# A change to a kernel

A Trainium2 kernel in Tile for eight cores. Each change is traced through the code before it is run; then its result is given, and at the end why.

## The inputs

From the reference program:

~~~python
D_MODEL = 1024
BATCH = 1
SEQ = 256
DEPTH = 2
N_GROUPS = 8
GROUP_DIM = D_MODEL // 16
MIX_W = N_GROUPS * GROUP_DIM
CONF_WIDTH = 31
LRU_CONV_WIDTH = 4
LRU_C = 8.0
SHORT_CONV_WIDTH = 3
MOBA_BLOCK = 256
MOBA_TOPK = 3
MOBA_QCHUNK = 32
ROPE_THETA = 10000.0
FFN_DIM = 2816
N_EXPERTS = 8
TOP_K = 2
EXPERT_DIM = 3584
EXPERT_ROWS = 256
EPS = 1e-6
N_EVEN = (DEPTH + 1) // 2
N_ODD = DEPTH // 2
kernel_name = "hybrid_conformer_rglru_shortconv_moba_moe"
F32 = jnp.float32
~~~

The reference program's inputs, by name, type and shape, before any split over the cores:

~~~text
x: bfloat16 [1, 256, 1024]
c: bfloat16 [1, 1024]
e_ada_w: bfloat16 [1, 1024, 6144]
e_ada_b: bfloat16 [1, 6144]
e_norm_mix: bfloat16 [1, 1024]
e_norm_ffn: bfloat16 [1, 1024]
e_w_in: bfloat16 [1, 1024, 2048]
e_conv_a_w: bfloat16 [1, 31, 512]
e_conv_a_b: bfloat16 [1, 512]
e_ln_a_g: bfloat16 [1, 512]
e_ln_a_b: bfloat16 [1, 512]
e_conv_b_w: bfloat16 [1, 4, 512]
e_conv_b_b: bfloat16 [1, 512]
e_lru_wa: bfloat16 [1, 8, 64, 64]
e_lru_ba: bfloat16 [1, 512]
e_lru_wx: bfloat16 [1, 8, 64, 64]
e_lru_bx: bfloat16 [1, 512]
e_lru_lambda: bfloat16 [1, 512]
e_w_out: bfloat16 [1, 1024, 1024]
e_ffn_wg: bfloat16 [1, 1024, 2816]
e_ffn_wu: bfloat16 [1, 1024, 2816]
e_ffn_wd: bfloat16 [1, 2816, 1024]
o_ada_w: bfloat16 [1, 1024, 6144]
o_ada_b: bfloat16 [1, 6144]
o_norm_mix: bfloat16 [1, 1024]
o_norm_ffn: bfloat16 [1, 1024]
o_w_in: bfloat16 [1, 1024, 3072]
o_conv_c_w: bfloat16 [1, 3, 512]
o_q_norm: bfloat16 [1, 64]
o_k_norm: bfloat16 [1, 64]
o_w_out: bfloat16 [1, 1024, 1024]
o_router_w: bfloat16 [1, 1024, 8]
o_router_b: bfloat16 [1, 8]
o_moe_wg: bfloat16 [1, 8, 1024, 3584]
o_moe_wu: bfloat16 [1, 8, 1024, 3584]
o_moe_wd: bfloat16 [1, 8, 3584, 1024]
~~~

## The kernel

This version passes the check below. Parts that the changes do not touch are left out, as marked.

~~~python
import numpy as np
import ml_dtypes
import concourse.bass as bass
from concourse import mybir
BF = mybir.dt.bfloat16
F32 = mybir.dt.float32
ALU = mybir.AluOpType
AF = mybir.ActivationFunctionType
AX = mybir.AxisListType
A8 = ("core_a", "core_b", "hbm")
G8 = [list(range(8))]
EPS = 1e-6
def input_shard_spec():
    return {
        "e_conv_a_w": (None, None, A8),
        "e_conv_a_b": (None, A8),
        "e_ln_a_g": (None, A8),
        "e_ln_a_b": (None, A8),
        "e_conv_b_w": (None, None, A8),
        "e_conv_b_b": (None, A8),
        "e_lru_wa": (None, A8, None, None),
        "e_lru_ba": (None, A8),
# ... lines 23 to 35 left out
HF = mybir.dt.float16
I32 = mybir.dt.int32
LNSET = "natural_log_exp_and_others"
EXSET = "exp_and_others"
ET = mybir.EngineType
# ... lines 41 to 60 left out
def kernel(tc, ins, outs):
# ... lines 62 to 69 left out
    V = nc.vector
    S = nc.scalar
    mm = nc.tensor.matmul
    with ExitStack() as st:
        P = st.enter_context(tc.sbuf_pool(name="sb", bufs=1))
        W = st.enter_context(tc.sbuf_pool(name="wk", bufs=2))
        RING = st.enter_context(tc.sbuf_pool(name="ring", bufs=6))
        PSA = st.enter_context(tc.psum_pool(name="psa", bufs=4))
        PSB = st.enter_context(tc.psum_pool(name="psb", bufs=4))
        PH = [None]
        phst = [None]
        def phase(name):
            if phst[0] is not None:
                phst[0].close()
            phst[0] = ExitStack()
            if name:
                PH[0] = phst[0].enter_context(tc.sbuf_pool(name=name, bufs=1, reuse_waits="tile"))
        st.callback(lambda: phase(None))
        st.enter_context(tc.manual_schedule(engines={ET.PE, ET.DVE, ET.Activation, ET.SP}))
        def pt(shape, dt, name):
            return P.tile(shape, dt, name=name)
        def pl(shape, dt, name, tag=None):
            return PH[0].tile(shape, dt, name=name, tag=tag or name)
        def pa(name, dt=F32):
            return PSA.tile([128, 512], dt, name=name, tag="a")
        def pb(name, dt=F32):
            return PSB.tile([128, 512], dt, name=name, tag="b")
        def stt(o, a, s, b, op0, op1, **kw):
            return V.scalar_tensor_tensor(out=o, in0=a, scalar=s, in1=b, op0=op0, op1=op1, **kw)
        def ts(o, a, s1, s2, op0, op1=None):
            if op1 is None:
                V.tensor_scalar(out=o, in0=a, scalar1=s1, scalar2=None, op0=op0)
            else:
                V.tensor_scalar(out=o, in0=a, scalar1=s1, scalar2=s2, op0=op0, op1=op1)
        def tt(o, a, b, op):
            V.tensor_tensor(out=o, in0=a, in1=b, op=op)
        def sigmul2(o, t, x):
            return stt(o, t, 1.0, x, ALU.add, ALU.mult)
        def bcast_ag(dst, src, pat="R p f -> S p R f"):
            with tc.collective(replica_groups=G8, shared_outs=[dst], sems=1) as cc:
                inc = cc.remote_dma_broadcast_einops(dst, src, remote_sem=cc.sems[0], repeat=pat)
                cc.wait_inc(cc.sems[0], inc, acquire=[dst])
        def a2a(dst, src):
            with tc.collective(replica_groups=G8, shared_outs=[dst], sems=1) as cc:
                inc = cc.remote_dma_broadcast_einops(dst, src, remote_sem=cc.sems[0], rearrange="R p S f -> S p R f")
                cc.wait_inc(cc.sems[0], inc, acquire=[dst])
# ... lines 116 to 118 left out
        def ld(out_, in_, kb):
            todo.append((out_, in_, kb))
        def after_(a, b):
            tc.add_manual_dep(
                a.ins,
                b.ins.name,
                mybir.DependencyInfo(mybir.DependencyClass.Sync, mybir.DependencyReason.DATA),
                reason="stream order",
            )
        def pump(kb, after=None, limit=1400):
            sent = 0
            while todo and sent < kb:
                out_, in_, n = todo.pop(0)
                ins_ = nc.sync.dma_start(out=out_, in_=in_)
                if after is not None and sent == 0:
                    after_(ins_, after)
                sent += n
                tot = n
                for old, okb in reversed(stream):
                    tot += okb
                    if tot > limit:
                        after_(ins_, old)
                        break
                stream.append((ins_, n))
# ... lines 143 to 148 left out
        CB = pt([128, 192], BF, "CB")
        CL = pt([128, 768], BF, "CL")
        CF = pt([128, 256], F32, "CF")
# ... lines 152 to 161 left out
        adat = RING.tile([128, 24 * 512], BF, name="adat", tag="ring")
        L0 = RING.tile([128, 24 * 512], BF, name="L0", tag="ring")
# ... lines 164 to 174 left out
        def fcols(f):
            return slice(f, 256, 2) if f < 2 else slice(256, 352)
# ... lines 177 to 218 left out
        owin = pt([128, 8, 6, 64], BF, "owin")
# ... lines 220 to 229 left out
        def moe_chunk(j):
            t = RING.tile([128, 24 * 512], BF, name=f"moe{j}", tag="ring")
            v = t[:].rearrange("p (a f) -> p a f", a=24)
            w = t[:, 8192:12288].rearrange("p (a f) -> p a f", a=4)
            for o, m in ((0, mg), (8, mu)):
                for i in range(8):
                    ld(v[:, o + i, :], m[:, i, j * 512 : (j + 1) * 512], 128)
            for i in range(4):
                for h in range(2):
                    ld(w[:, i, h * 512 : h * 512 + 512], md[:, j * 4 + i, h * 512 : h * 512 + 512], 128)
            moe.append((v, w))
# ... lines 241 to 243 left out
        ident = CB[:, 0:128]
# ... lines 245 to 249 left out
        identf = identf_t[:]
        def warm(o, n):
            for _ in range(n):
                mm(o, ident, wz[:], start=True, stop=True)
# ... lines 254 to 257 left out
        YA = pl([128, 272], HF, "YA")
        V.memset(YA[:], 0.0)
        YB = pl([128, 259], HF, "YB")
# ... lines 261 to 266 left out
        V.reciprocal(out=cT[:, 0, :], in_=cT[:, 0, :])
# ... lines 268 to 279 left out
        def ada_mm(a, n, name):
            p = pa(name)
            for j in range(n):
                for k in range(8):
                    mm(p[:, j : j + 1], a[:, k, j * 128 : (j + 1) * 128], cab[:, k : k + 1], start=k == 0, stop=k == 7)
            return p
        def ada_ag(p, n, bias, name):
            m = pt([128, n], F32, f"{name}m")
            mi = V.tensor_tensor(out=m[:], in0=p[:, 0:n], in1=bias, op=ALU.add)
            if name == "ma":
                pump(2976, mi)
            rcv = pt([128, 8, n], F32, f"{name}r")
            bcast_ag(rcv[:], m[:])
            return rcv[:].rearrange("p r n -> p (r n)")
        def mod_A(sc, g, name):
            a = pt([128, 8], F32, name)
            stt(a[:], sc, 1.0, g, ALU.add, ALU.mult)
            return a[:]
        pm = ada_mm(ada[0], 2, "ma")
        p = pa("pkAT")
        mm(p[:, 0:18], pkA[:], ident[0:18, 0:18], start=True, stop=True)
        KA = pt([128, 18], F32, "KA")
        V.tensor_copy(out=KA[:], in_=p[:, 0:18])
        p = pa("pkWT")
        mm(p[:, 0:20], pkW[:], ident[0:20, 0:20], start=True, stop=True)
        KW = pt([128, 20], F32, "KW")
        M0 = ada_ag(pm, 2, KA[:, 16:18], "ma")
        q = nc.gpsimd
        q.dma_start(out=lw[64:128, 0, 64:128], in_=ins["e_lru_wa"][0, 0])
        q.dma_start(out=lw[64:128, 1, 64:128], in_=ins["e_lru_wx"][0, 0])
# ... lines 310 to 323 left out
        q.dma_start(out=rb[:], in_=ins["o_router_b"][:, :])
        xT = [pb(f"xT{i}") for i in range(4)]
        for c in range(8):
            for h in range(2):
                o = (c % 2) * 256 + h * 128
                mm(xT[c // 2][:, o : o + 128], xt[:, h, c * 128 : (c + 1) * 128], dr[:, h, :], start=True, stop=True)
        V.tensor_copy(out=KW[:], in_=p[:, 0:20])
        dgB = pl([128, 4, 128], BF, "dgB")
        tt(
            dgB[64:128],
            ident[64:128].unsqueeze(1).to_broadcast([64, 4, 128]),
            KW[64:128, 16:20].unsqueeze(2).to_broadcast([64, 4, 128]),
            ALU.mult,
        )
        dgA = pl([128, 16, 64], BF, "dgA")
        tt(
            dgA[:],
            half2.unsqueeze(1).to_broadcast([128, 16, 64]),
            KW[:, 0:16].unsqueeze(2).to_broadcast([128, 16, 64]),
            ALU.mult,
        )
        plam = pa("plam")
        mm(plam[:, 0:1], pkL[:], ident[0:1, 0:1], start=True, stop=True)
        lam = plam[64:128, 0:1]
        l1 = pt([128, 4], F32, "l1")
        nl = l1[64:128]
        S.activation(nl[:, 0:1], lam, AF.Abs)
        S.activation(nl[:, 1:2], nl[:, 0:1], AF.Exp, scale=-1.0)
        S.activation(nl[:, 2:3], nl[:, 1:2], AF.Ln, bias=1.0)
        S.preload_act_table_set(EXSET)
        u1 = pa("u1")
        u0 = pa("u0")
        warm(u1[:], 4)
        A00 = mod_A(M0[:, 8:16], KA[:, 8:16], "A00")
        hT = pl([128, 8, 256], HF, "hT")
        for c in range(8):
            src = xT[c // 2][:, (c % 2) * 256 : (c % 2) * 256 + 256]
            if (c // 2) % 2 == 0:
                ts(hT[:, c, :], src, A00[:, c : c + 1], M0[:, c : c + 1], ALU.mult, ALU.add)
            else:
                S.activation(hT[:, c, :], src, AF.Identity, bias=M0[:, c : c + 1], scale=A00[:, c : c + 1])
        for k in range(8):
            for gt, u in ((1, u1), (0, u0)):
                mm(u[:, 0:256], win[:, k, gt, :, :].rearrange("p a b -> p (a b)"), hT[:, k, :], start=k == 0, stop=k == 7)
        p = pa("pkBT")
        mm(p[:, 0:3], pkB[:], ident[0:3, 0:3], start=True, stop=True)
        K2 = pt([128, 3], F32, "K2")
        xbp = pb("xbp")
        warm(xbp[:], 2)
        tg = pl([64, 256], F32, "tg")
        S.activation(tg[:], u1[0:64, 0:256], AF.Tanh, scale=0.5)
        V.tensor_copy(out=YB[64:128, 3:259], in_=u0[64:128, 0:256])
        ya = pl([64, 256], HF, "ya")
        sigmul2(ya[:], tg[:], u0[0:64, 0:256])
        S.activation(YA[64:128, 14:270], ya[:], AF.Copy)
        V.tensor_copy(out=YA[0:64, 30:272], in_=ya[:, 0:242])
        for k in range(4):
# ... lines 381 to 383 left out
        V.tensor_copy(out=K2[:], in_=p[:, 0:3])
        hb = pt([128, 2], F32, "hb")
        L4 = pt([128, 2], F32, "L4")
        stt(nl[:, 3:4], lam, 0.0, nl[:, 2:3], ALU.min, ALU.subtract)
        ts(L4[64:128, 0:1], nl[:, 3:4], 4.0, None, ALU.mult)
        ts(L4[64:128, 1:2], nl[:, 3:4], -4.0, None, ALU.mult)
        ts(xb[64:128, :], xbp[64:128, 0:256], K2[64:128, 0:1], None, ALU.add)
        gr = pb("gr")
        cv = pb("cv")
        for k in range(16):
            if k == 5:
                mm(gr[:, 0:256], lw[64:128, 0, :], xb[64:128, :], start=True, stop=True)
                mm(gr[:, 256:512], lw[64:128, 1, :], xb[64:128, :], start=True, stop=True)
            mm(cv[0:64, 0:256], dgA[:, k, :], YA[:, k : k + 256], start=k == 0, stop=k == 15)
        ts(hb[:], K2[:, 1:3], 0.5, None, ALU.mult)
        lr = pl([128, 6, 256], F32, "lr")
        L = lambda i: lr[64:128, i, :]
        S.activation(L(0), gr[64:128, 0:256], AF.Tanh, scale=0.5, bias=hb[64:128, 0:1])
        S.activation(L(3), L(0), AF.Tanh, scale=L4[64:128, 1:2], bias=L4[64:128, 1:2])
        S.activation(L(1), gr[64:128, 256:512], AF.Tanh, scale=0.5, bias=hb[64:128, 1:2])
        bg = pl([128, 4, 256], F32, "bg", "xt")
        B = lambda i: bg[64:128, i, :]
        S.activation(B(0), u1[64:128, 0:256], AF.Copy)
        ts(L(3), L(3), 1e-18, None, ALU.max)
        tt(B(1), B(0), B(0), ALU.mult)
        ts(B(1), B(1), 0.044715 * 0.7978845608028654, 0.7978845608028654, ALU.mult, ALU.add)
        tt(B(1), B(1), B(0), ALU.mult)
        S.activation(B(2), B(1), AF.Tanh)
        ts(yc[:], cv[0:64, 0:256], K2[0:64, 0:1], None, ALU.add)
        sq = pl([64, 256], BF, "sq")
        S.activation(sq[:], cv[0:64, 0:256], AF.Square, bias=K2[0:64, 0:1])
        stp = pa("stp")
        for i, y_ in enumerate((yc, sq)):
            for h in range(2):
                mm(stp[:, 2 * i + h : 2 * i + h + 1], y_[:, h * 128 : (h + 1) * 128], onesb[0:64, 0:1], start=True, stop=True)
        stm = pl([128, 4], F32, "stm")
        pump(2468, V.tensor_copy(out=stm[:], in_=stp[:, 0:4]))
        sta = pl([128, 8, 4], F32, "sta")
        bcast_ag(sta[:], stm[:])
        pm = ada_mm(ada[1], 4, "mb")
        p = pa("pkCT")
        mm(p[:, 0:34], pkC[:], ident[0:34, 0:34], start=True, stop=True)
        KC = pt([128, 34], F32, "KC")
        V.tensor_copy(out=KC[:], in_=p[:, 0:34])
        warm(p[:], 7)
        M1 = ada_ag(pm, 4, KC[:, 0:4], "mb")
        S.preload_act_table_set(LNSET)
        S.activation(L(4), L(3), AF.Ln, scale=2.0)
        S.activation(L(3), L(3), AF.Ln, bias=1.0)
        S.activation(L(2), L(0), AF.Exp, scale=L4[64:128, 0:1], bias=L4[64:128, 0:1])
        sigmul2(L(5), L(1), xb[64:128, :])
        sigmul2(B(3), B(2), B(0))
        tt(L(4), L(4), L(3), ALU.subtract)
        S.activation(L(4), L(4), AF.Exp, scale=0.5)
        tt(L(5), L(5), L(4), ALU.mult)
        lst = pl([128, 4, 2], F32, "lst")
        lsum = pl([128, 4], F32, "lsum")
        V.tensor_reduce(out=lsum[:], in_=sta[:].rearrange("p r s -> p s r"), axis=AX.X, op=ALU.add)
        stt(lst[:, 0, :], lsum[:, 0:2], 1.0 / 262144, lsum[:, 0:2], ALU.mult, ALU.mult)
        stt(lst[:, 1, :], lsum[:, 2:4], 1.0 / 512, lst[:, 0, :], ALU.mult, ALU.subtract)
        ts(lst[:, 1, :], lst[:, 1, :], 0.0, None, ALU.max)
        S.activation(lst[:, 2, :], lst[:, 1, :], AF.Ln, bias=epst[:])
        rn = pl([128, 2, 2], HF, "rn")
        S.activation(rn[:, 0, :], lst[:, 2, :], AF.Exp, scale=-0.5)
        S.preload_act_table_set(EXSET)
        stt(rn[:, 1, :], lsum[:, 0:2], -1.0 / 512, rn[:, 0, :], ALU.mult, ALU.mult)
        V.tensor_tensor_scan(out=L(0), data0=L(2), data1=L(5), initial=0.0, op0=ALU.mult, op1=ALU.add)
        def own(M, name):
            k = M.shape[1] // 8
            t = pt([128, k], F32, name)
            V.tensor_copy(out=t[:].unsqueeze(2), in_=M.rearrange("p (s c) -> p s c", c=8)[:, :, bass.ds(pid, 1)])
            return t
        def fbias(ks):
            for k in ks:
                for wi, w_ in enumerate((wg, wu)):
                    mm(fbp[wi][0:1, 0:352], H01[:, k : k + 1], w_[:, k, :], start=k == 0, stop=k == 7)
        H01 = pt([128, 8], HF, "H01")
        V.tensor_copy(out=H01[:], in_=M1[:, 8:16])
        fbp = [pa("fbp0"), pa("fbp1")]
        fbias(range(1))
        lnb = pa("lnb")
        for i in range(2):
            for h in range(2):
                mm(
                    lnb[0:64, i * 256 + h * 128 : i * 256 + (h + 1) * 128],
                    rn[:, i, h : h + 1].to_broadcast([128, 64]),
                    ident,
                    start=True,
                    stop=True,
                )
        xres = pt([128, 256], F32, "xres")
        p = pa("xown")
        for h in range(2):
            mm(p[:, h * 128 : (h + 1) * 128], xo[:, h, :], ident, start=True, stop=True)
        xown = p
        fbias(range(1, 8))
        ymix = pl([128, 256], HF, "ymix")
        ln = pl([64, 4, 256], F32, "ln", "hT")
        tt(ln[:, 2, :], yc[:], lnb[0:64, 0:256], ALU.mult)
        tt(ln[:, 2, :], ln[:, 2, :], lnb[0:64, 256:512], ALU.add)
        S.activation(ln[:, 3, :], ln[:, 2, :], AF.Tanh, scale=hb[0:64, 0:1], bias=hb[0:64, 1:2])
        ts(ln[:, 1, :], ln[:, 2, :], hb[0:64, 0:1], hb[0:64, 1:2], ALU.mult, ALU.add)
        stt(ymix[64:128, :], L(0), 0.25, B(3), ALU.mult, ALU.mult)
        pump(768, sigmul2(ymix[0:64, :], ln[:, 3, :], ln[:, 1, :]))
        def pre_scale(G, sc, gain, idx):
            a = pt([128, 2], F32, f"pa{idx}")
            stt(a[:, 0:1], sc, 1.0, gain, ALU.add, ALU.mult)
            tt(a[:, 1:2], a[:, 0:1], G, ALU.mult)
            xA = P.tile([128, 256], F32, name=f"xA{idx}", tag="xA")
            ts(xA[:], xres[:], a[:, 0:1], None, ALU.mult)
            return a, xA, G
        def send_x(po, pre, idx, offpath=None):
            a, xA, G = pre
            snd = P.tile([128, 256], HF, name=f"sx{idx}", tag="sx")
            stt(snd[:], po, a[:, 1:2], xA[:], ALU.mult, ALU.add)
            ha = P.tile([128, 8, 256], HF, name=f"ha{idx}", tag="ha")
            sta = P.tile([128, 8, 2], F32, name=f"sta{idx}", tag="sta")
            stm = P.tile([128, 2], F32, name=f"stm{idx}", tag="stm")
            sq = P.tile([128, 256], BF, name=f"sq{idx}", tag="sqx")
            with tc.collective(replica_groups=G8, shared_outs=[ha[:], sta[:]], sems=2) as cc:
                i0 = cc.remote_dma_broadcast_einops(ha[:], snd[:], remote_sem=cc.sems[0], repeat="R p f -> S p R f")
                stt(xres[:], po, G, xres[:], ALU.mult, ALU.add)
                pp = pa(f"nrm{idx}")
                S.activation(sq[:], xres[:], AF.Square)
                for h in range(2):
                    mm(pp[:, h : h + 1], sq[:, h * 128 : (h + 1) * 128], onesb[:, 0:1], start=True, stop=True)
                pump((2400, 4700, 99999)[idx], V.tensor_copy(out=stm[:], in_=pp[:, 0:2]))
                i1 = cc.remote_dma_broadcast_einops(sta[:], stm[:], remote_sem=cc.sems[1], repeat="R p f -> S p R f")
                cc.wait_inc(cc.sems[0], i0, acquire=[ha[:]])
                cc.wait_inc(cc.sems[1], i1, acquire=[sta[:]])
            return ha, sta
        def rstd(sta, idx, dt=F32):
            ls = P.tile([128, 2], F32, name=f"ls{idx}", tag="ls")
            V.tensor_reduce(out=ls[:], in_=sta[:].rearrange("p r s -> p s r"), axis=AX.X, op=ALU.add)
            r_ = P.tile([128, 2], F32, name=f"rst{idx}", tag="rst")
            S.activation(ls[:], ls[:], AF.Ln, scale=1.0 / 1024, bias=epst[:])
            S.activation(r_[:], ls[:], AF.Exp, scale=-0.5)
            return r_
        def rstd_rows(r_, idx):
            rh = P.tile([128, 2], HF, name=f"rh{idx}", tag="rh")
            V.tensor_copy(out=rh[:], in_=r_[:])
            R = pa(f"R{idx}")
            for h in range(2):
                mm(R[:, h * 128 : (h + 1) * 128], rh[:, h : h + 1].to_broadcast([128, 128]), ident, start=True, stop=True)
            Rs = P.tile([128, 256], F32, name=f"Rs{idx}", tag="Rs")
            S.activation(Rs[:], R[:, 0:256], AF.Copy)
            return Rs
        def gather_y(y, name):
            ya_ = P.tile([128, 8, 256], HF, name=f"{name}y", tag="rcv")
            bcast_ag(ya_[:], y[:])
            return ya_
        yall = gather_y(ymix, "l0")
        fbr = pl([1, 2, 352], F32, "fbr", "xb2")
        V.tensor_copy(out=xres[:], in_=xown[:, 0:256])
        O1 = own(M1, "O1")
        KO = own(KC[:, 10:34], "KO")
        pre = pre_scale(O1[:, 0:1], O1[:, 2:3], KO[:, 0:1], 0)
        for wi in range(2):
            S.activation(fbr[:, wi, :], fbp[wi][0:1, 0:352], AF.Copy)
        S.preload_act_table_set(LNSET)
        V.tensor_copy(out=identf, in_=ident)
        po = pb("po0")
        fbt = pa("fbt")
        K3 = pt([64, 3], F32, "K3")
        gq = pt([128, 2, 64], F32, "gq")
        CS = pt([128, 2, 2, 2, 64], F32, "CS")
        p = pa("pk3T")
        mm(p[0:64, 0:3], pk3[:], ident[0:3, 0:3], start=True, stop=True)
        V.tensor_copy(out=K3[:], in_=p[0:64, 0:3])
        p = pa("qkg")
        mm(p[:, 0:128], onesb[0:1, :], qkr[:], start=True, stop=True)
        ts(gq[:, 0, :], p[:, 0:64], 0.125, None, ALU.mult)
        V.tensor_copy(out=gq[:, 1, :], in_=p[:, 64:128])
        for f in range(3):
            n = 128 if f < 2 else 96
            for wi in range(2):
                mm(fbt[0:n, 2 * f + wi : 2 * f + wi + 1], fbr[:, wi, fcols(f)], identf[0:1, 0:1], start=True, stop=True)
        fb = pt([128, 3, 2], F32, "fb")
        fbh = pt([128, 3, 2], F32, "fbh")
        for f in range(3):
            n = 128 if f < 2 else 96
            V.tensor_copy(out=fb[0:n, f], in_=fbt[0:n, 2 * f : 2 * f + 2])
            ts(fbh[0:n, f], fbt[0:n, 2 * f : 2 * f + 2], 0.5, None, ALU.mult)
        for h in range(2):
            for a in range(2):
                tt(CS[:, h, a, 0, :], rope_t[:, h, 0, :], gq[:, a, :], ALU.mult)
                tt(CS[:, h, a, 1, 0:32], rope_t[:, h, 1, 0:32], gq[:, a, 32:64], ALU.mult)
                tt(CS[:, h, a, 1, 32:64], rope_t[:, h, 1, 32:64], gq[:, a, 0:32], ALU.mult)
        warm(po[:], 2)
        for r in range(8):
            mm(po[:, 0:256], wout[:, r, :], yall[:, r, :], start=r == 0, stop=r == 7)
        ha, sta = send_x(po[:, 0:256], pre, 0)
        R = rstd(sta, 0)
        warm(po[:], 5)
        S.preload_act_table_set(EXSET)
        phase("phB")
        act = pl([128, 3, 256], HF, "act")
        mcm = pt([128, 6], F32, "mcm")
        mcr = pt([128, 8, 6], F32, "mcr")
        acts = [pl([128, 8, 256], HF, f"acts{f}") for f in range(3)]
        with tc.collective(replica_groups=G8, shared_outs=[a[:] for a in acts] + [mcr[:]], sems=4) as cc:
            incs = []
            Rs = None
            def finish_act(f, n, g_, t_):
                stt(g_[0:n, 1], g_[0:n, 1], fb[0:n, f, 1:2], g_[0:n, 0], ALU.add, ALU.mult)
                si = sigmul2(act[0:n, f, :], t_[0:n], g_[0:n, 1])
                if f == 2:
                    pump(1100, si)
                incs.append(cc.remote_dma_broadcast_einops(acts[f][0:n], act[0:n, f, :], remote_sem=cc.sems[f], repeat="R p f -> S p R f"))
            late = None
            for f in range(3):
                n = 128 if f < 2 else 96
                gu = pb(f"gu{f}")
                for wi, w_ in enumerate((wg, wu)):
                    for k in range(8):
                        mm(gu[0:n, wi * 256 : wi * 256 + 256], w_[:, k, fcols(f)], ha[:, k, :], start=k == 0, stop=k == 7)
                    if f == 0 and wi == 0:
                        Rs = rstd_rows(R, 0)
                g_ = pl([128, 2, 256], F32, f"fg{f}")
                for wi in range(2):
                    tt(g_[0:n, wi], gu[0:n, wi * 256 : wi * 256 + 256], Rs[0:n], ALU.mult)
                if late:
                    finish_act(*late)
                t_ = W.tile([128, 256], F32, name=f"ft{f}", tag="ft")
                S.activation(t_[0:n], g_[0:n, 0], AF.Tanh, scale=0.5, bias=fbh[0:n, f, 0:1])
                if f < 2:
                    S.activation(g_[0:n, 0], g_[0:n, 0], AF.Identity, bias=fb[0:n, f, 0:1])
                else:
                    ts(g_[0:n, 0], g_[0:n, 0], fb[0:n, f, 0:1], None, ALU.add)
                late = (f, n, g_, t_)
            finish_act(*late)
            pm = ada_mm(ada[2], 6, "mc")
            tt(mcm[:], pm[:, 0:6], KC[:, 4:10], ALU.add)
            im = cc.remote_dma_broadcast_einops(mcr[:], mcm[:], remote_sem=cc.sems[3], repeat="R p f -> S p R f")
            for f in range(3):
                cc.wait_inc(cc.sems[f], incs[f], acquire=[acts[f][:]])
            cc.wait_inc(cc.sems[3], im, acquire=[mcr[:]])
        M2 = mcr[:].rearrange("p r n -> p (r n)")
        S.preload_act_table_set(LNSET)
        G01 = pt([128, 1], F32, "G01")
        ts(G01[:], O1[:, 3:4], 0.5, None, ALU.mult)
        O2 = own(M2, "O2")
        pre = pre_scale(G01[:], O2[:, 1:2], KO[:, 1:2], 1)
        H1 = pt([128, 2, 8], HF, "H1")
        V.tensor_copy(out=H1[:, 0, :], in_=M2[:, 0:8])
        V.tensor_copy(out=H1[:, 1, :], in_=M2[:, 24:32])
        H11 = M2[:, 24:32]
        po = pb("po1")
        for f in range(3):
            n = 128 if f < 2 else 96
            warm(gu[:], 3)
            for r in range(8):
                mm(po[:, 0:256], wd2[:, r, f, :] if f < 2 else wd3[0:n, r, :], acts[f][0:n, r, :], start=f == 0 and r == 0, stop=f == 2 and r == 7)
        ha, sta = send_x(po[:, 0:256], pre, 1)
        qbp = pa("qbp")
        for k in range(8):
            mm(qbp[:, 0:192], H1[:, 0, k : k + 1].to_broadcast([128, 128]), owin[:, k, 3:6, :].rearrange("p a b -> p (a b)"), start=k == 0, stop=k == 7)
        qb = pt([128, 192], F32, "qb")
        V.tensor_copy(out=qb[:], in_=qbp[:, 0:192])
        vbp = pa("vbp")
        for k in range(8):
            mm(vbp[:, 0:1], owin[:, k, 0:2, :].rearrange("p a b -> p (a b)"), H1[:, 0, k : k + 1], start=k == 0, stop=k == 7)
        for k in range(8):
            mm(vbp[0:64, 1:2], owin[:, k, 2, :], H1[:, 0, k : k + 1], start=k == 0, stop=k == 7)
        for k in range(8):
            mm(vbp[:, 2:10], H1[:, 1, k : k + 1].to_broadcast([128, 128]), rw[:, k, :], start=k == 0, stop=False)
        mm(vbp[:, 2:10], onesb[0:1, :], rb[:], start=False, stop=True)
        vb = pt([128, 10], F32, "vb")
        V.tensor_copy(out=vb[:, 0:1], in_=vbp[:, 0:1])
        V.tensor_copy(out=vb[0:64, 1:2], in_=vbp[0:64, 1:2])
        V.tensor_copy(out=vb[:, 2:10], in_=vbp[:, 2:10])
        R = rstd(sta, 1)
        phase("phC")
        qkv = pa("qkv")
        warm(qkv[:], 2)
        qv = qkv[:].rearrange("p (h f) -> p h f", h=2)
        for h in range(2):
            for k in range(8):
                mm(qv[:, h, 0:192], ha[:, k, h * 128 : (h + 1) * 128], owin[:, k, 3:6, :].rearrange("p a b -> p (a b)"), start=k == 0, stop=k == 7)
        q_ = pl([128, 2, 192], F32, "q_")
        for h in range(2):
            stt(q_[:, h, :], qv[:, h, 0:192], R[:, h : h + 1], qb[:], ALU.mult, ALU.add)
        v0, v1 = pa("v0"), pa("v1")
        for k in range(8):
            mm(v0[:, 0:256], owin[:, k, 0:2, :].rearrange("p a b -> p (a b)"), ha[:, k, :], start=k == 0, stop=k == 7)
        for k in range(8):
            mm(v1[0:64, 0:256], owin[:, k, 2, :], ha[:, k, :], start=k == 0, stop=k == 7)
        Rs = rstd_rows(R, 1)
        qs = pl([128, 2, 128], F32, "qs")
        S.activation(qs[:], q_[:, :, 0:128], AF.Square, scale=0.125)
        qk4 = q_[:, :, 0:128].rearrange("p h (a d) -> p h a d", a=2)
        ra = pl([128, 2, 2, 64], F32, "ra")
        rb_ = pl([128, 2, 2, 64], F32, "rb_")
        tt(ra[:], qk4, CS[:, :, :, 0, :], ALU.mult)
        tt(rb_[:, :, :, 0:32], qk4[:, :, :, 32:64], CS[:, :, :, 1, 0:32], ALU.mult)
        tt(rb_[:, :, :, 32:64], qk4[:, :, :, 0:32], CS[:, :, :, 1, 32:64], ALU.mult)
        qss = pl([128, 2, 2], F32, "qss")
        V.tensor_reduce(out=qss[:], in_=qs[:].rearrange("p h (a d) -> p h a d", a=2), axis=AX.X, op=ALU.add)
        S.activation(qss[:], qss[:], AF.Ln, bias=epst[:])
        S.activation(qss[:], qss[:], AF.Exp, scale=-0.5)
        S.preload_act_table_set(EXSET)
        tt(ra[:], ra[:], rb_[:], ALU.add)
        tt(ra[:], ra[:], qss[:].unsqueeze(3).to_broadcast([128, 2, 2, 64]), ALU.mult)
        vt = pl([128, 2, 128], HF, "vt")
        V.memset(vt[:, :, 0:64], 0.0)
        vr = pl([128, 2, 256], F32, "vr")
        tt(vr[:, 0, :], v0[:, 0:256], Rs[:], ALU.mult)
        tt(vr[0:64, 1, :], v1[0:64, 0:256], Rs[0:64], ALU.mult)
        cs_ = pl([64, 256], F32, "cs_")
        tp = pb("tp")
        for a in range(2):
            for h in range(2):
                mm(tp[0:64, a * 256 + h * 128 : a * 256 + (h + 1) * 128], ra[:, h, a, :], identf, start=True, stop=True)
        qf = pl([64, 2, 256], F32, "qf")
        S.activation(qf[:].rearrange("p a b -> p (a b)"), tp[0:64, :], AF.Copy)
        S.activation(vt[:, :, 64:128], q_[:, :, 128:192], AF.Copy)
        S.activation(cs_[:], vr[64:128, 0, :], AF.Identity, bias=vb[64:128, 0:1])
        cc_ = pl([64, 4, 258], F32, "cc_")
        V.memset(cc_[:, 0, 0:2], 0.0)
        stt(cc_[:, 0, 2:258], vr[0:64, 0, :], vb[0:64, 0:1], cs_[:], ALU.add, ALU.mult)
        ts(cc_[:, 1, 0:256], cc_[:, 0, 0:256], K3[:, 0:1], None, ALU.mult)
        stt(cc_[:, 2, 0:256], cc_[:, 0, 1:257], K3[:, 1:2], cc_[:, 1, 0:256], ALU.mult, ALU.add)
        stt(cc_[:, 3, 0:256], cc_[:, 0, 2:258], K3[:, 2:3], cc_[:, 2, 0:256], ALU.mult, ALU.add)
        sc = pb("sc")
        hs = ((0, 128), (128, 384))
        mm(sc[:, 0:384], ident, cmask, start=True, stop=False, skip_group_check=True)
        for h, (lo, hi) in enumerate(hs):
            mm(sc[:, lo:hi], qf[:, 0, h * 128 : (h + 1) * 128], qf[:, 1, 0 : hi - lo], start=False, stop=True, skip_group_check=True)
        mx = pl([128, 3, 2], F32, "mx")
        pr = pl([128, 384], HF, "pr")
        dp = pl([128, 2, 128], HF, "dp")
        for h in (1, 0):
            lo, hi = hs[h]
            V.tensor_reduce(out=mx[:, 0, h : h + 1], in_=sc[:, lo:hi], axis=AX.X, op=ALU.max, negate=True)
        for h in (1, 0):
            lo, hi = hs[h]
            S.activation(pr[:, lo:hi], sc[:, lo:hi], AF.Exp, bias=mx[:, 0, h : h + 1], accum_out=mx[:, 1, h : h + 1])
        ymo = pl([128, 256], HF, "ymo")
        stt(ymo[0:64, :], vr[0:64, 1, :], vb[0:64, 1:2], cc_[:, 3, 0:256], ALU.add, ALU.mult)
        for h in (1, 0):
            V.reciprocal(out=mx[:, 2, h : h + 1], in_=mx[:, 1, h : h + 1])
            ts(dp[:, h, :], ident, mx[:, 2, h : h + 1], None, ALU.mult)
        prt = [pb("prt0"), pb("prt1")]
        pT = pl([128, 3, 128], HF, "pT")
        av = pb("av")
        for i in range(2):
            mm(prt[1][:, i * 128 : (i + 1) * 128], pr[:, 128 + i * 128 : 256 + i * 128], dp[:, 1, :], start=True, stop=True)
        mm(prt[0][:, 0:128], pr[:, 0:128], dp[:, 0, :], start=True, stop=True)
        S.activation(pT[:, 0, :], prt[0][:, 0:128], AF.Copy)
        V.tensor_copy(out=pT[:, 1:3, :].rearrange("p a b -> p (a b)"), in_=prt[1][:, 0:256])
        mm(av[:, 0:128], vt[:, 0, :], pT[:, 0, :], start=True, stop=True)
        mm(av[:, 128:256], vt[:, 0, :], pT[:, 1, :], start=True, stop=False)
        mm(av[:, 128:256], vt[:, 1, :], pT[:, 2, :], start=False, stop=True)
        pump(700, S.activation(ymo[64:128, :], av[64:128, 0:256], AF.Copy))
        yall = gather_y(ymo, "l1")
        pre = pre_scale(O2[:, 2:3], O2[:, 4:5], KO[:, 2:3], 2)
        S.preload_act_table_set(LNSET)
        po = pb("po2")
        warm(po[:], 8)
        for r in range(8):
            mm(po[:, 0:256], owout[:, r, :], yall[:, r, :], start=r == 0, stop=r == 7)
        ha, sta = send_x(po[:, 0:256], pre, 2)
        gub = []
        for i in range(3):
            g = pa(f"gub{i}")
            V.memset(g[:], 0.0)
            gub.append(g)
        R = rstd(sta, 2)
        S.preload_act_table_set(EXSET)
        phase("phD")
        lgp = pb("lgp")
        warm(lgp[:], 4)
        for h in range(2):
            for c in range(8):
                mm(lgp[:, h * 8 : h * 8 + 8], ha[:, c, h * 128 : (h + 1) * 128], rw[:, c, :], start=c == 0, stop=c == 7)
        lgt = pl([128, 2, 8], F32, "lgt")
        for h in range(2):
            stt(lgt[:, h, :], lgp[:, h * 8 : h * 8 + 8], R[:, h : h + 1], vb[:, 2:10], ALU.mult, ALU.add)
        m8 = pl([128, 2, 8], F32, "m8")
        for h in range(2):
            V.max(out=m8[:, h, :], in_=lgt[:, h, :])
        gt_ = pl([128, 6, 2], F32, "gt_")
        V.tensor_copy(out=gt_[:, 0, :].unsqueeze(2), in_=lgt[:, :, bass.ds(pid, 1)])
        msk = pl([128, 2], BF, "msk")
        tt(msk[:], gt_[:, 0, :], m8[:, :, 1], ALU.is_ge)
        htok = pl([128, 2, 1024], HF, "htok")
        htp = [pb(f"htp{i}") for i in range(4)]
        cnt = None
        slot = pl([128, 2], F32, "slot")
# ... lines 773 to 775 left out
        for i in range(4):
            t = htp[i]
            h = i // 2
            if i == 3:
                cnt = pb("cnt")
                mm(cnt[:, 0:1], tri, msk[:, 0:1], start=True, stop=True)
                mm(cnt[:, 1:2], tri, msk[:, 1:2], start=True, stop=False)
# ... lines 783 to 785 left out
            for c in range(4):
                cc = (i % 2) * 4 + c
                mm(t[:, c * 128 : (c + 1) * 128], ha[:, cc, h * 128 : (h + 1) * 128], ident, start=True, stop=True)
            if i < 3:
                S.activation(htok[:, h, (i % 2) * 512 : (i % 2) * 512 + 512], t[:], AF.Copy)
            else:
                stt(slot[:], cnt[:, 0:2], 1.0, msk[:], ALU.mult, ALU.mult)
                ts(slot[:], slot[:], -1.0, None, ALU.add)
                for hh in range(2):
                    ts(Pm[:, hh, :], iota, slot[:, hh : hh + 1], R[:, hh : hh + 1], ALU.is_equal, ALU.mult)
                V.tensor_copy(out=htok[:, h, (i % 2) * 512 : (i % 2) * 512 + 512], in_=t[:])
        ts(nf[:, 0:1], cnt[:, 2:3], 1.0, None, ALU.max)
        V.tensor_copy(out=ni[:], in_=nf[:])
        xgp = [pb(f"xgp{i}") for i in range(4)]
        for c in range(8):
            o = (c % 2) * 256
# ... lines 802 to 804 left out
        for c in range(8):
            src = xgp[c // 2][:, (c % 2) * 256 : (c % 2) * 256 + 256]
            if (c // 2) % 2 == 0:
                ts(xg[:, c, :], src, H11[:, c : c + 1], None, ALU.add)
            else:
                S.activation(xg[:, c, :], src, AF.Identity, bias=H11[:, c : c + 1])
        T = nc.tensor
        sn = T.shape_register(0)
# ... lines 813 to 819 left out
        def combine_weights():
            tt(gt_[:, 1, :], gt_[:, 0, :], m8[:, :, 0], ALU.subtract)
            tt(gt_[:, 2, :], m8[:, :, 1], m8[:, :, 0], ALU.subtract)
            S.activation(gt_[:, 1:3, :], gt_[:, 1:3, :], AF.Exp)
            ts(gt_[:, 2, :], gt_[:, 2, :], 1.0, None, ALU.add)
            V.reciprocal(out=gt_[:, 2, :], in_=gt_[:, 2, :])
            stt(gt_[:, 1, :], gt_[:, 1, :], 0.5, gt_[:, 2, :], ALU.mult, ALU.mult)
            for h in range(2):
                ts(Pw[:, h, :], iota, slot[:, h : h + 1], gt_[:, 1, h : h + 1], ALU.is_equal, ALU.mult)
        def combine_weights_T():
            pwp = pa("pwp")
            for sl in range(2):
                for h in range(2):
                    o = sl * 256 + h * 128
                    mm(pwp[:, o : o + 128], Pw[:, h, sl * 128 : (sl + 1) * 128], ident, start=True, stop=True)
            S.activation(PwT[:].rearrange("p a b -> p (a b)"), pwp[:], AF.Copy)
            tt(
                dgt[:],
                ident.unsqueeze(1).to_broadcast([128, 8, 128]),
                M2[:, 40:48].unsqueeze(2).to_broadcast([128, 8, 128]),
                ALU.mult,
            )
        yp = [pb(f"yp{i}") for i in range(4)]
        prev = []
        def down(item):
# ... lines 845 to 856 left out
        for j in range(7):
            v = moe[j][0]
            for f in range(4):
# ... lines 860 to 870 left out
                t_ = W.tile([128, 256], F32, name=f"mt{j}_{f}", tag="ft")
                S.activation(t_[:], g[:, 0:256], AF.Tanh, scale=0.5)
                s_ = W.tile([128, 256], F32, name=f"ms{j}_{f}", tag="fs")
                sigmul2(s_[:], t_[:], g[:, 0:256])
                a = W.tile([128, 256], BF, name=f"ma{j}_{f}", tag="ma", bufs=3)
                tt(a[:], s_[:], g[:, 256:512], ALU.mult)
                if j == 0 and f < 2:
                    for i in (2 * f, 2 * f + 1):
# ... lines 879 to 888 left out
        snd = P.tile([128, 8, 256], HF, name="snd3", tag="ha")
        for i in range(4):
            if i % 2 == 0:
                V.tensor_copy(out=yT[:, i, :], in_=yp[i][:])
            else:
                S.activation(yT[:, i, :], yp[i][:], AF.Copy)
        for i in range(4):
            tp_ = pa(f"ytp{i}")
            for m in range(4):
                mm(tp_[:, m * 128 : (m + 1) * 128], yT[:, i, m * 128 : (m + 1) * 128], dgt[:, 2 * i + m // 2, :], start=True, stop=True)
            if i % 2 == 0:
                V.tensor_copy(out=ysb[:, i, :], in_=tp_[:])
            else:
                S.activation(ysb[:, i, :], tp_[:], AF.Copy)
        for i in range(4):
            p_ = pb(f"po3_{i}")
            for cc in range(2):
                for sl in range(2):
# ... lines 907 to 910 left out
            else:
                S.activation(snd[:, 2 * i : 2 * i + 2, :].rearrange("p a b -> p (a b)"), p_[:], AF.Copy)
        rcv = P.tile([128, 8, 256], HF, name="rcv3", tag="rcv")
        a2a(rcv[:], snd[:])
        om = pl([128, 256], BF, "om")
        for h in range(2):
            sm = pa(f"sm{h}")
            if h == 0:
                warm(sm[:], 5)
            mm(sm[:, 0:128], xres[:, h * 128 : (h + 1) * 128], identf, start=True, stop=False)
            for r in range(8):
                mm(sm[:, 0:128], rcv[:, r, h * 128 : (h + 1) * 128], ident, start=False, stop=r == 7)
            if h == 0:
                V.tensor_copy(out=om[:, 0:128], in_=sm[:, 0:128])
            else:
                S.activation(om[:, 128:256], sm[:, 0:128], AF.Copy)
        oat = RING.tile([128, 24 * 512], BF, name="oat", tag="ring")
        oa = oat[:, 0:2048].rearrange("p (r d) -> p r d", r=8)
# ... lines 929 to 932 left out
~~~

## The check

Each version is built for the chip and then run in the instruction-level simulator with its race detector on. The run must end, and the outputs must be finite and agree with the reference within bounds. A version can fail by a data race, a semaphore race, a deadlock, NaN or inf, wrong values, a read of memory that it has not written, or a refusal by the build. The simulator fills memory that was never written with NaN and refuses most reads of bytes that still belong to an earlier tile. Tile gives a tile its slot at its first write; tiles of one tag take their slots in the order in which the code first writes them, while other ready work may be reordered; a deadlock over slots is found when the kernel is built.

## Change 1, to the kernel above

~~~diff
--- before.py
+++ after.py
@@ -505,6 +505,8 @@
                 stt(xres[:], po, G, xres[:], ALU.mult, ALU.add)
                 pp = pa(f"nrm{idx}")
                 S.activation(sq[:], xres[:], AF.Square)
+                if idx == 1:
+                    warm(pp[:], 4)
                 for h in range(2):
                     mm(pp[:, h : h + 1], sq[:, h * 128 : (h + 1) * 128], onesb[:, 0:1], start=True, stop=True)
                 pump((2400, 4700, 99999)[idx], V.tensor_copy(out=stm[:], in_=pp[:, 0:2]))
@@ -525,6 +527,8 @@
             R = pa(f"R{idx}")
             for h in range(2):
                 mm(R[:, h * 128 : (h + 1) * 128], rh[:, h : h + 1].to_broadcast([128, 128]), ident, start=True, stop=True)
+            return R
+        def rows_copy(R, idx):
             Rs = P.tile([128, 256], F32, name=f"Rs{idx}", tag="Rs")
             S.activation(Rs[:], R[:, 0:256], AF.Copy)
             return Rs
@@ -598,7 +602,7 @@
                     for k in range(8):
                         mm(gu[0:n, wi * 256 : wi * 256 + 256], w_[:, k, fcols(f)], ha[:, k, :], start=k == 0, stop=k == 7)
                     if f == 0 and wi == 0:
-                        Rs = rstd_rows(R, 0)
+                        Rs = rows_copy(rstd_rows(R, 0), 0)
                 g_ = pl([128, 2, 256], F32, f"fg{f}")
                 for wi in range(2):
                     tt(g_[0:n, wi], gu[0:n, wi * 256 : wi * 256 + 256], Rs[0:n], ALU.mult)
@@ -640,6 +644,27 @@
             mm(qbp[:, 0:192], H1[:, 0, k : k + 1].to_broadcast([128, 128]), owin[:, k, 3:6, :].rearrange("p a b -> p (a b)"), start=k == 0, stop=k == 7)
         qb = pt([128, 192], F32, "qb")
         V.tensor_copy(out=qb[:], in_=qbp[:, 0:192])
+        R = rstd(sta, 1)
+        phase("phC")
+        vt = pl([128, 2, 128], HF, "vt")
+        V.memset(vt[:, :, 0:64], 0.0)
+        cc_ = pl([64, 4, 258], F32, "cc_")
+        V.memset(cc_[:, 0, 0:2], 0.0)
+        qkv = pa("qkv")
+        warm(qkv[:], 2)
+        qv = qkv[:].rearrange("p (h f) -> p h f", h=2)
+        for h in range(2):
+            for k in range(8):
+                mm(qv[:, h, 0:192], ha[:, k, h * 128 : (h + 1) * 128], owin[:, k, 3:6, :].rearrange("p a b -> p (a b)"), start=k == 0, stop=k == 7)
+        R1 = rstd_rows(R, 1)
+        q_ = pl([128, 2, 192], F32, "q_")
+        for h in range(2):
+            stt(q_[:, h, :], qv[:, h, 0:192], R[:, h : h + 1], qb[:], ALU.mult, ALU.add)
+        v0, v1 = pb("v0"), pb("v1")
+        for k in range(8):
+            mm(v0[:, 0:256], owin[:, k, 0:2, :].rearrange("p a b -> p (a b)"), ha[:, k, :], start=k == 0, stop=k == 7)
+        for k in range(8):
+            mm(v1[0:64, 0:256], owin[:, k, 2, :], ha[:, k, :], start=k == 0, stop=k == 7)
         vbp = pa("vbp")
         for k in range(8):
             mm(vbp[:, 0:1], owin[:, k, 0:2, :].rearrange("p a b -> p (a b)"), H1[:, 0, k : k + 1], start=k == 0, stop=k == 7)
@@ -648,67 +673,54 @@
         for k in range(8):
             mm(vbp[:, 2:10], H1[:, 1, k : k + 1].to_broadcast([128, 128]), rw[:, k, :], start=k == 0, stop=False)
         mm(vbp[:, 2:10], onesb[0:1, :], rb[:], start=False, stop=True)
-        vb = pt([128, 10], F32, "vb")
-        V.tensor_copy(out=vb[:, 0:1], in_=vbp[:, 0:1])
-        V.tensor_copy(out=vb[0:64, 1:2], in_=vbp[0:64, 1:2])
-        V.tensor_copy(out=vb[:, 2:10], in_=vbp[:, 2:10])
-        R = rstd(sta, 1)
-        phase("phC")
-        qkv = pa("qkv")
-        warm(qkv[:], 2)
-        qv = qkv[:].rearrange("p (h f) -> p h f", h=2)
-        for h in range(2):
-            for k in range(8):
-                mm(qv[:, h, 0:192], ha[:, k, h * 128 : (h + 1) * 128], owin[:, k, 3:6, :].rearrange("p a b -> p (a b)"), start=k == 0, stop=k == 7)
-        q_ = pl([128, 2, 192], F32, "q_")
-        for h in range(2):
-            stt(q_[:, h, :], qv[:, h, 0:192], R[:, h : h + 1], qb[:], ALU.mult, ALU.add)
-        v0, v1 = pa("v0"), pa("v1")
-        for k in range(8):
-            mm(v0[:, 0:256], owin[:, k, 0:2, :].rearrange("p a b -> p (a b)"), ha[:, k, :], start=k == 0, stop=k == 7)
-        for k in range(8):
-            mm(v1[0:64, 0:256], owin[:, k, 2, :], ha[:, k, :], start=k == 0, stop=k == 7)
-        Rs = rstd_rows(R, 1)
         qs = pl([128, 2, 128], F32, "qs")
         S.activation(qs[:], q_[:, :, 0:128], AF.Square, scale=0.125)
+        Rs = rows_copy(R1, 1)
         qk4 = q_[:, :, 0:128].rearrange("p h (a d) -> p h a d", a=2)
         ra = pl([128, 2, 2, 64], F32, "ra")
         rb_ = pl([128, 2, 2, 64], F32, "rb_")
         tt(ra[:], qk4, CS[:, :, :, 0, :], ALU.mult)
         tt(rb_[:, :, :, 0:32], qk4[:, :, :, 32:64], CS[:, :, :, 1, 0:32], ALU.mult)
-        tt(rb_[:, :, :, 32:64], qk4[:, :, :, 0:32], CS[:, :, :, 1, 32:64], ALU.mult)
         qss = pl([128, 2, 2], F32, "qss")
         V.tensor_reduce(out=qss[:], in_=qs[:].rearrange("p h (a d) -> p h a d", a=2), axis=AX.X, op=ALU.add)
+        tt(rb_[:, :, :, 32:64], qk4[:, :, :, 0:32], CS[:, :, :, 1, 32:64], ALU.mult)
         S.activation(qss[:], qss[:], AF.Ln, bias=epst[:])
         S.activation(qss[:], qss[:], AF.Exp, scale=-0.5)
-        S.preload_act_table_set(EXSET)
+        S.activation(vt[:, :, 64:128], q_[:, :, 128:192], AF.Copy)
         tt(ra[:], ra[:], rb_[:], ALU.add)
         tt(ra[:], ra[:], qss[:].unsqueeze(3).to_broadcast([128, 2, 2, 64]), ALU.mult)
-        vt = pl([128, 2, 128], HF, "vt")
-        V.memset(vt[:, :, 0:64], 0.0)
+        vb = pt([128, 10], F32, "vb")
+        V.tensor_copy(out=vb[:, 0:1], in_=vbp[:, 0:1])
+        V.tensor_copy(out=vb[0:64, 1:2], in_=vbp[0:64, 1:2])
+        V.tensor_copy(out=vb[:, 2:10], in_=vbp[:, 2:10])
         vr = pl([128, 2, 256], F32, "vr")
         tt(vr[:, 0, :], v0[:, 0:256], Rs[:], ALU.mult)
         tt(vr[0:64, 1, :], v1[0:64, 0:256], Rs[0:64], ALU.mult)
         cs_ = pl([64, 256], F32, "cs_")
-        tp = pb("tp")
-        for a in range(2):
+        S.activation(cs_[:], vr[64:128, 0, :], AF.Identity, bias=vb[64:128, 0:1])
+        tp = [pa("tpq"), pa("tpk")]
+        for a in (1, 0):
             for h in range(2):
-                mm(tp[0:64, a * 256 + h * 128 : a * 256 + (h + 1) * 128], ra[:, h, a, :], identf, start=True, stop=True)
+                mm(tp[a][0:64, h * 128 : (h + 1) * 128], ra[:, h, a, :], identf, start=True, stop=True)
         qf = pl([64, 2, 256], F32, "qf")
-        S.activation(qf[:].rearrange("p a b -> p (a b)"), tp[0:64, :], AF.Copy)
-        S.activation(vt[:, :, 64:128], q_[:, :, 128:192], AF.Copy)
-        S.activation(cs_[:], vr[64:128, 0, :], AF.Identity, bias=vb[64:128, 0:1])
-        cc_ = pl([64, 4, 258], F32, "cc_")
-        V.memset(cc_[:, 0, 0:2], 0.0)
-        stt(cc_[:, 0, 2:258], vr[0:64, 0, :], vb[0:64, 0:1], cs_[:], ALU.add, ALU.mult)
-        ts(cc_[:, 1, 0:256], cc_[:, 0, 0:256], K3[:, 0:1], None, ALU.mult)
-        stt(cc_[:, 2, 0:256], cc_[:, 0, 1:257], K3[:, 1:2], cc_[:, 1, 0:256], ALU.mult, ALU.add)
-        stt(cc_[:, 3, 0:256], cc_[:, 0, 2:258], K3[:, 2:3], cc_[:, 2, 0:256], ALU.mult, ALU.add)
+        V.tensor_copy(out=qf[:, 1, :], in_=tp[1][0:64, 0:256])
+        S.activation(qf[:, 0, :], tp[0][0:64, 0:256], AF.Copy)
+        ymo = pl([128, 256], HF, "ymo")
+        gp = nc.gpsimd
+        gp.scalar_tensor_tensor(out=cc_[:, 0, 2:258], in0=vr[0:64, 0, :], scalar=vb[0:64, 0:1], in1=cs_[:], op0=ALU.add, op1=ALU.mult)
+        gp.tensor_scalar(out=cc_[:, 1, 0:256], in0=cc_[:, 0, 0:256], scalar1=K3[:, 0:1], scalar2=None, op0=ALU.mult)
+        for i in (1, 2):
+            gp.scalar_tensor_tensor(
+                out=cc_[:, i + 1, 0:256], in0=cc_[:, 0, i : i + 256], scalar=K3[:, i : i + 1], in1=cc_[:, i, 0:256], op0=ALU.mult, op1=ALU.add
+            )
+        gp.scalar_tensor_tensor(out=ymo[0:64, :], in0=vr[0:64, 1, :], scalar=vb[0:64, 1:2], in1=cc_[:, 3, 0:256], op0=ALU.add, op1=ALU.mult)
         sc = pb("sc")
         hs = ((0, 128), (128, 384))
         mm(sc[:, 0:384], ident, cmask, start=True, stop=False, skip_group_check=True)
+        warm(v0[:], 2)
         for h, (lo, hi) in enumerate(hs):
             mm(sc[:, lo:hi], qf[:, 0, h * 128 : (h + 1) * 128], qf[:, 1, 0 : hi - lo], start=False, stop=True, skip_group_check=True)
+        warm(v0[:], 5)
         mx = pl([128, 3, 2], F32, "mx")
         pr = pl([128, 384], HF, "pr")
         dp = pl([128, 2, 128], HF, "dp")
@@ -718,8 +730,6 @@
         for h in (1, 0):
             lo, hi = hs[h]
             S.activation(pr[:, lo:hi], sc[:, lo:hi], AF.Exp, bias=mx[:, 0, h : h + 1], accum_out=mx[:, 1, h : h + 1])
-        ymo = pl([128, 256], HF, "ymo")
-        stt(ymo[0:64, :], vr[0:64, 1, :], vb[0:64, 1:2], cc_[:, 3, 0:256], ALU.add, ALU.mult)
         for h in (1, 0):
             V.reciprocal(out=mx[:, 2, h : h + 1], in_=mx[:, 1, h : h + 1])
             ts(dp[:, h, :], ident, mx[:, 2, h : h + 1], None, ALU.mult)
@@ -737,7 +747,6 @@
         pump(700, S.activation(ymo[64:128, :], av[64:128, 0:256], AF.Copy))
         yall = gather_y(ymo, "l1")
         pre = pre_scale(O2[:, 2:3], O2[:, 4:5], KO[:, 2:3], 2)
-        S.preload_act_table_set(LNSET)
         po = pb("po2")
         warm(po[:], 8)
         for r in range(8):
~~~

### Trace

1. The hunks, in order.
 a. `send_x`: for `idx == 1`, `warm(pp[:], 4)` is issued before the statistics matmuls (PSUM tag "a", tile nrm1).
 b. `rstd_rows` now returns the PSUM tile `R`. A new `rows_copy` does the ACT copy into `Rs`.
 c. The idx 0 caller composes the two functions.
 d. `rstd(sta, 1)`, `phase("phC")`, the `vt` and `cc_` memsets, `qkv`, `R1`, `q_` and `v0`/`v1` move ahead of `vbp`. `v0`/`v1` change from tag "a" to tag "b".
 e. The `vb` copies move down, and `Rs = rows_copy(R1, 1)` follows `qs`. `preload_act_table_set(EXSET)` goes. `tp` becomes two tag "a" tiles, written for a=1 first. `qf` is filled by DVE and ACT. Four convolution steps and the `ymo[0:64]` product go to GpSimd.
 f. `warm(v0[:], 2)` and `warm(v0[:], 5)` surround the score matmuls.
 g. The old `ymo` line and the later `preload_act_table_set(LNSET)` go.

2. Hunk a. Could warming spoil the sums? `warm` issues `mm(o, ident, wz[:], start=True, stop=True)`, a full-width write. The statistics then write columns 0 and 1 with `start=True`, which overwrites. The reader takes `pp[:, 0:2]`, and matmuls write PSUM in issue order on TensorE. `wz` and `ident` already feed `warm(po[:], 5)`. The sums are untouched.

3. Tag "a" has 4 slots. First writes run pk3T s0, qkg s1, fbt s2, nrm0 s3, R0 s0, pm s1, nrm1 s2, qbp s3, qkv s0, R1 s1, vbp s2, tpk s3, tpq s0, nrm2 s1, gub0 s2, gub1 s3, gub2 s0. tpk precedes tpq because the loop is `for a in (1, 0)`. Does any first write wait for something behind it?
 - qkv needs R0 read: the ACT copy into Rs0, long issued.
 - R1 needs pm read: the `mcm` add.
 - vbp needs nrm1 read: the `stm` copy.
 - tpk needs the `qb` copy, which DVE issues before `rstd`.
 - tpq needs both `q_` instructions, on which `ra` already depends.
 - nrm2 needs `rows_copy(R1, 1)`; gub0 needs the three `vb` copies; gub1 and gub2 need the two `qf` copies.
 Every wait points backwards.

4. Tag "b", same method: po0 s0, gu0 s1, gu1 s2, gu2 s3, po1 s0, v0 s1, v1 s2, sc s3, prt1 s0, prt0 s2, av s1, po2 s3. v0 replaces gu0, whose readers are the `g_` products. sc replaces gu2, last written by `warm(gu[:], 3)`, earlier on PE. prt1 needs po1's two readers in `send_x`. prt0 replaces v1, so it needs the second `vr` product. av replaces v0, whose last access is `warm(v0[:], 5)`, ahead of it on PE, and po2 needs the reductions and Exps of `sc`. No slot is requested before its holder's last use is issued.

5. In-order queues around the moved block.
 - PE: qkv, R1, v0, v1, vbp, tpk, tpq, mask, warm 2, scores, warm 5, prt.
 - DVE: `ls`, memsets, `rh`, `q_` twice, `ra`, `rb_`, `qss`, `rb_`, `ra` twice, `vb`, `vr` twice, `qf[:,1]`, maxima.
 - ACT: Ln, Exp, `qs`, `Rs`, Ln, Exp, `vt` copy, `cs_`, `qf[:,0]`, Exp.
 R1 on PE waits for `rh`, which waits for ACT's rstd Exp. `q_` waits for qkv, already ahead of R1. The `qss` Ln waits for the DVE reduce, which waits for `qs`. `vr` waits for `Rs`, earlier on ACT; `cs_` waits for `vr` and `vb`. The transposes wait for the final `ra`, and `qf` waits for them. No cycle arises.

6. Do the v0 warms destroy live data? `tt(vr[:, 0, :], v0[:, 0:256], Rs[:], ALU.mult)` is traced earlier and is v0's only reader, so `warm(v0[:], 2)` gets a write-after-read wait on DVE. That DVE instruction needs only earlier PE and ACT work. The mask matmul left `sc` accumulating with `stop=False`. The Trainium skill's PSUM page says a starting matmul clears bits only over its own 2 KiB bank. v0 is s1 and sc is s3, so the scores still add onto the mask.

7. Bank sharing. tpk is read by DVE and tpq by ACT, in two tiles and so two banks. `vbp` groups share one bank, but each finishes its accumulation before the next `start=True`: column 0, column 1, then 2:10, which accumulates through `rb`. Clearing bits leaves finished data in place.

8. `phase("phC")` moves earlier: are phB bytes still live? Its first bytes were `act` (3×256×2 = 1536) and then `acts0` (8×256×2 = 4096). `vt` takes 512 bytes and `cc_` 4×258×4 = 4128, spanning act and part of acts0. The acts readers are the po1 matmuls, traced before; the incoming writes are closed by `cc.wait_inc(cc.sems[f], incs[f], acquire=[acts[f][:]])`. `act` is a source of remote sends, and the pool has `reuse_waits="tile"`, so the memsets wait for its accessors. After the phase change vbp reads H1, owin, rw, onesb and rb; H1 and owin come from `pt`, and rw is read again in phD. No phB tile is named later.

9. The GpSimd chain. Can each operand be reached? `vr`, `vb`, `cs_`, `cc_`, `K3` and `ymo` are all SBUF tiles, so the ban on PSUM is respected. All operands start at partition 0 and cover 64. The product ahead of the loop writes `cc_[:, 0, 2:258]`; columns 0:2 come from the DVE memset. For i=1 the read is 1:257 with plane 1, writing plane 2; for i=2 the read is 2:258 with plane 2, writing plane 3. Those are the old formulas. Is every byte written? Every byte that the chain reads, yes. Whether the builder accepts `scalar_tensor_tensor` on this engine is not stated by the Trainium skill; it describes GpSimd elementwise work as slow, not forbidden.

10. GpSimd ordering. Cores work on their own 16 partitions and these steps stay in one partition, so stale reads across cores do not arise; Tile also adds the semaphores. `ymo[0:64]` is written by GpSimd and `ymo[64:128]` by ACT; `gather_y(ymo, "l1")` reads both and follows both. GpSimd is absent from `manual_schedule`, so its order follows dependencies, and its inputs never depend on the later gather.

11. Activation tables. LNSET is active from before `pre_scale(G01…)`. Between there and `rstd(sta, 2)` ACT runs Square, Copy, Identity, Ln and Exp. The Trainium skill's ScalarE page says the ln/exp set holds both anchors and that cheap functions fill every set. The next Tanh is in the moe loop, after the kept EXSET preload. Removing the pair leaves every function available.

12. Names and numbers. `R` in the `q_` loop is the rstd tile; the PSUM rows are `R1`. `rows_copy` writes `Rs` on 128×256 before `vr` reads it. `qf[:, 0, :]` and `qf[:, 1, :]` keep the q/k roles, since a=0 is tpq and a=1 tpk. `vt[:, :, 64:128]` is filled before `av`.

13. Weighing: no certain or possible fault was found. The riskiest new access is the overwrite of v0 by `warm`; the earlier-traced `vr` product closes it. The remaining doubt is the acceptance of the GpSimd form. A pass is forecast.

Verdict before the run: it passes the check (chance of passing: 83 in 100).

### Result

The version was refused by the build.

~~~text
ValueError: I-1024: Engine Pool is invalid for TensorScalarPtr instruction. Must be DVE. A scalar_tensor_tensor runs only on the Vector engine (DVE), and the compiler refuses the program. Use nc.vector.scalar_tensor_tensor
~~~

## Trying a fix

The build refuses a Pool instruction: I-1024 says that a scalar_tensor_tensor, built as TensorScalarPtr, must be DVE. The change creates `gp = nc.gpsimd` and issues four of them there: the product into `cc_[:, 0, 2:258]`, the two taps of `for i in (1, 2)` and the product into `ymo[0:64, :]`. Before the change all four ran through `stt` on `V`. Step 9 left this acceptance open. A repair has to give Pool another form of the same arithmetic. Returning the chain to `V` would also do, but would undo the offload. Two `tensor_tensor` instructions replace each refused one, with the column scalar broadcast along the row. The message names TensorScalarPtr, and `gp.tensor_scalar` also takes a pointer scalar, so it likely risks the same refusal and gets the same form.

~~~diff
--- before.py
+++ after.py
@@ -708,11 +708,12 @@
         ymo = pl([128, 256], HF, "ymo")
         gp = nc.gpsimd
-        gp.scalar_tensor_tensor(out=cc_[:, 0, 2:258], in0=vr[0:64, 0, :], scalar=vb[0:64, 0:1], in1=cs_[:], op0=ALU.add, op1=ALU.mult)
-        gp.tensor_scalar(out=cc_[:, 1, 0:256], in0=cc_[:, 0, 0:256], scalar1=K3[:, 0:1], scalar2=None, op0=ALU.mult)
+        gp.tensor_tensor(out=vr[0:64, 0, :], in0=vr[0:64, 0, :], in1=vb[0:64, 0:1].to_broadcast([64, 256]), op=ALU.add)
+        gp.tensor_tensor(out=cc_[:, 0, 2:258], in0=vr[0:64, 0, :], in1=cs_[:], op=ALU.mult)
+        gp.tensor_tensor(out=cc_[:, 1, 0:256], in0=cc_[:, 0, 0:256], in1=K3[:, 0:1].to_broadcast([64, 256]), op=ALU.mult)
         for i in (1, 2):
-            gp.scalar_tensor_tensor(
-                out=cc_[:, i + 1, 0:256], in0=cc_[:, 0, i : i + 256], scalar=K3[:, i : i + 1], in1=cc_[:, i, 0:256], op0=ALU.mult, op1=ALU.add
-            )
-        gp.scalar_tensor_tensor(out=ymo[0:64, :], in0=vr[0:64, 1, :], scalar=vb[0:64, 1:2], in1=cc_[:, 3, 0:256], op0=ALU.add, op1=ALU.mult)
+            gp.tensor_tensor(out=cc_[:, i + 1, 0:256], in0=cc_[:, 0, i : i + 256], in1=K3[:, i : i + 1].to_broadcast([64, 256]), op=ALU.mult)
+            gp.tensor_tensor(out=cc_[:, i + 1, 0:256], in0=cc_[:, i + 1, 0:256], in1=cc_[:, i, 0:256], op=ALU.add)
+        gp.tensor_tensor(out=vr[0:64, 1, :], in0=vr[0:64, 1, :], in1=vb[0:64, 1:2].to_broadcast([64, 256]), op=ALU.add)
+        gp.tensor_tensor(out=ymo[0:64, :], in0=vr[0:64, 1, :], in1=cc_[:, 3, 0:256], op=ALU.mult)
         sc = pb("sc")
         hs = ((0, 128), (128, 384))
~~~

No instruction of the refused form remains on Pool, and the Trainium skill's GPSIMD page describes a TENSOR_TENSOR add there. The nine instructions keep the old formulas, use no new space and start at partition 0. The in-place adds on `vr` touch rows that nothing reads afterwards except the chain itself. The risks left are the broadcast operand on Pool and a fault elsewhere in the change that the refusal hid; a pass is likelier. Chance of passing: 84 in 100.

The patched version passed the check.

The run confirms that the build accepts `tensor_tensor` with a broadcast column on Pool, in-place adds included, and that the values agree; the patched version was not run on a chip. The patch cures the fault for the check and keeps the offload, giving up the fused form: five Pool instructions become nine. No run shows that `gp.tensor_scalar` had to be replaced. No other printed line needs mending.

## Why change 1 failed

The rule that decides the case is that a `scalar_tensor_tensor` is accepted on the Vector engine alone. It comes from the build's message, which refuses the pair of engine and instruction whatever the operands hold. Before the change these lines were protected by `stt`, which always issues on `V`. A plain `tensor_tensor` is a different form, which the build takes on GpSimd for the adds and multiplies of this chain.

On a chip. The build refuses this version, so no program exists and nothing reaches a chip.

The trace in hindsight. Step 9 went wrong. It saw that the acceptance of the form on GpSimd was open, and passed on because elementwise work there is slow, not forbidden. It had checked that the operands lie in SBUF, which does not settle whether the engine takes the form. Step 13 then named the `v0` warm as the riskiest access and left the GpSimd form as a remaining doubt. Its sentence "no certain or possible fault was found" was false, because that doubt was itself a possible fault and proved to be the real one.

The printed code marked the pair as new: every `scalar_tensor_tensor` printed in the kernel before the change goes through `stt`, on `V`, and the printed GpSimd compute lines all come from the change; the earlier ones issue DMAs. That does not prove refusal; the engine rule itself had to be known.

The refused build never exercised the ordering argument of step 10. The patched version kept the chain on GpSimd and passed, so the check found no fault in that ordering or in the rest of the change.

To carry over. When a change moves an instruction to another engine, check that the very instruction form is allowed there before checking its data: a `scalar_tensor_tensor` must stay on the Vector engine. Operands in SBUF do not show that GpSimd accepts it.
